# A change to a kernel

A Trainium2 kernel in Tile for eight cores. Each change is traced through the code before it is run; then its result is given, and at the end why.

## The inputs

From the reference program:

~~~python
D_MODEL = 2048
BATCH = 1
SEQ = 256
DEPTH = 1
DEC_BATCH = 1
DEC_SEQ = 256
PAST_LEN = 128
GRID_W = 64
NA_HEADS = 8
NA_HEAD_DIM = 128
NA_WIN_H = 8
NA_WIN_W = 16
MLA_HEADS = 8
Q_LORA = 512
KV_LORA = 512
NOPE_DIM = 128
ROPE_DIM = 64
V_DIM = 128
ROPE_BASE = 10000.0
Q_BLOCK = 128
N_EXPERTS = 16
EC_CAPACITY = 2
EXPERT_FF = 1024
EPS = 1e-6
NA_WIDTH = NA_HEADS * NA_HEAD_DIM
MLA_WIDTH = MLA_HEADS * V_DIM
MIX_WIDTH = NA_WIDTH + MLA_WIDTH
QK_DIM = NOPE_DIM + ROPE_DIM
P_TOTAL = 3 * NA_WIDTH + Q_LORA + KV_LORA + ROPE_DIM
SPLITS = (NA_WIDTH, 2 * NA_WIDTH, 3 * NA_WIDTH, 3 * NA_WIDTH + Q_LORA, 3 * NA_WIDTH + Q_LORA + KV_LORA)
kernel_name = 'hymba_na_mla_expert_choice_encoder'
_drawn_inputs = setup_float32
def setup_float32(seed: int = 0) -> dict:
    key = jax.random.key(0)
    ks = jax.random.split(key, 24)
    f32 = jnp.float32
    L = DEPTH
    def nrm(k, shape, fan_in):
        return jax.random.normal(k, shape, f32) * (fan_in ** -0.5)
    def gain(k, shape):
        return 1.0 + 0.05 * jax.random.normal(k, shape, f32)
    return {
        'x_prompt': jax.random.normal(ks[0], (BATCH, SEQ, D_MODEL), f32),
        'x_sample': jax.random.normal(ks[1], (DEC_BATCH, DEC_SEQ, D_MODEL), f32),
        'norm1_g': gain(ks[2], (L, D_MODEL)),
        'w_in': nrm(ks[3], (L, D_MODEL, P_TOTAL), D_MODEL),
        'na_q_norm': gain(ks[4], (L, NA_HEAD_DIM)),
        'na_k_norm': gain(ks[5], (L, NA_HEAD_DIM)),
        'na_rpb': 0.02 * jax.random.normal(ks[6], (L, NA_HEADS, 2 * NA_WIN_H - 1, 2 * NA_WIN_W - 1), f32),
        'q_a_norm': gain(ks[7], (L, Q_LORA)),
        'w_q_up': nrm(ks[8], (L, Q_LORA, MLA_HEADS * QK_DIM), Q_LORA),
        'kv_a_norm': gain(ks[9], (L, KV_LORA)),
        'w_kv_up': nrm(ks[10], (L, KV_LORA, MLA_HEADS * (NOPE_DIM + V_DIM)), KV_LORA),
        'mla_qn_norm': gain(ks[11], (L, NOPE_DIM)),
        'mla_qr_norm': gain(ks[12], (L, ROPE_DIM)),
        'mla_kn_norm': gain(ks[13], (L, NOPE_DIM)),
        'mla_kr_norm': gain(ks[14], (L, ROPE_DIM)),
        'na_out_norm': gain(ks[15], (L, NA_WIDTH)),
        'mla_out_norm': gain(ks[16], (L, MLA_WIDTH)),
        'w_out': nrm(ks[17], (L, MIX_WIDTH, D_MODEL), MIX_WIDTH),
        'norm2_g': gain(ks[18], (L, D_MODEL)),
        'w_router': nrm(ks[19], (L, D_MODEL, N_EXPERTS), D_MODEL),
        'w_gate': nrm(ks[20], (L, N_EXPERTS, D_MODEL, EXPERT_FF), D_MODEL),
        'w_up': nrm(ks[21], (L, N_EXPERTS, D_MODEL, EXPERT_FF), D_MODEL),
        'w_down': nrm(ks[22], (L, N_EXPERTS, EXPERT_FF, D_MODEL), EXPERT_FF),
    }
def setup_float32(seed=0):
    import zlib
    import numpy as np
    out = dict(_drawn_inputs(seed))
    spreads = {}
    factors = {'na_rpb': 3.702,
     'mla_qr_norm': 3.684,
     'mla_kr_norm': 3.103,
     'mla_qn_norm': 4.958,
     'mla_kn_norm': 4.629,
     'norm2_g': 2.785}
    for name, (base, spread) in spreads.items():
        noise = np.random.default_rng([zlib.crc32(name.encode()), seed]).standard_normal(out[name].shape)
        drawn = base * np.exp(spread * noise) if base else spread * noise
        out[name] = __import__('jax').numpy.asarray(drawn.astype(out[name].dtype))
    for name, factor in factors.items():
        out[name] = (out[name] * factor).astype(out[name].dtype)
    return out
def setup_inputs():
    return {k: jnp.asarray(v).astype(jnp.bfloat16) for k, v in setup_float32(0).items()}
~~~

## The kernel

This version passes the check below. Parts that the changes do not touch are left out, as marked.

~~~python
import numpy as np
from concourse import bass, mybir
CORES = ("core_a", "core_b", "hbm")
F32 = mybir.dt.float32
BF = mybir.dt.bfloat16
F16 = mybir.dt.float16
F32R = mybir.dt.float32r
ACT = mybir.ActivationFunctionType
ALU = mybir.AluOpType
AX = mybir.AxisListType
EPS = 1e-6
GROUPS = [list(range(8))]
KB = 1024
N_C = 15
CHUNK_AT = ([134 + 4 * i for i in range(N_C)] + [54 + 4 * i for i in range(7)] + [82 + 4 * i for i in range(9)]
            + [34, 38] + [42, 46, 50] + [0, 4, 8, 12])
def input_shard_spec():
    return {
        "na_rpb": (None, CORES, None, None),
        "q_a_norm": (None, ("core_b", "hbm")),
        "kv_a_norm": (None, ("core_b", "hbm")),
        "w_q_up": (None, None, CORES),
# ... lines 23 to 30 left out
def _tables():
    i = np.arange(256)
    inv = (1.0 / (np.float32(10000.0) ** (np.arange(16, dtype=np.float32) / np.float32(16)))).astype(np.float32)
    ar = (i // 64).astype(np.float32)[:, None] * inv
    ac = (i % 64).astype(np.float32)[:, None] * inv
    tab = np.zeros((128, 256), np.float32)
    for d in range(64):
        a = ar if d < 32 else ac
        j = d % 16
        tab[d] = np.cos(a[:, j])
        tab[64 + d] = np.sin(a[:, j]) * (-1.0 if d % 32 < 16 else 1.0)
    eye = np.eye(128, dtype=np.float32)
    dup = (np.arange(128)[:, None] % 64 == np.arange(128)[None, :] % 64).astype(np.float32)
    rsum = (np.arange(128)[:, None] % 16 == np.arange(16)[None, :]).astype(np.float32)
    slot = (np.arange(128) % 32 + 1).astype(np.float32)[:, None]
    erep = np.zeros((128, 8, 2, 128), np.float32)
    for s in range(2):
        for e in range(16):
            for el in range(2):
                if e % 2 == el:
                    c0 = el * 64 + s * 32
                    erep[s * 32 + e, e // 2, s, c0:c0 + 32] = 1.0
    return tab, eye, dup, rsum, slot, erep.reshape(128, 2048)
def kernel(tc, ins, outs):
    nc = tc.nc
    pid = nc.partition_id()
    tab, eye, dup, rsum, slot, erep = _tables()
    erep_t = erep
    iota = np.tile(np.arange(1, 33, dtype=np.float32)[None], (128, 1))
# ... lines 60 to 65 left out
    d_erep = nc.inline_tensor(erep_t, name="c_erep")
# ... lines 67 to 75 left out
    with ExitStack() as ctx:
        sb = ctx.enter_context(tc.tile_pool(name="sb", bufs=1))
        ar = ctx.enter_context(tc.tile_pool(name="ar", bufs=1))
        wk = ctx.enter_context(tc.tile_pool(name="wk", bufs=3))
        def at(off, shape, dt, name, bufs=1):
            return ar.tile(shape, dt, name=name, tag=name, offset=int(off * KB), bufs=bufs)
        psp = ctx.enter_context(tc.tile_pool(name="ps", bufs=8, space=bass.MemoryType.PSUM))
        dr = ctx.enter_context(tc.tile_pool(name="dr", bufs=1, space=bass.MemoryType.DRAM))
        def ps(shape=(128, 512), dt=F32, name="ps"):
            return psp.tile(list(shape), dt, name=name, tag="ps")
        V, S, G, T = nc.vector, nc.scalar, nc.gpsimd, nc.tensor
        mm = T.matmul
        def rsq(out, in_, scale=1.0, bias=0.0):
            S.activation(out=out, in_=in_, func=ACT.Ln, scale=scale, bias=bias)
            S.activation(out=out, in_=out, func=ACT.Exp, scale=-0.5)
        S.preload_act_table_set("natural_log_exp_and_others")
        DEP = mybir.DependencyInfo(mybir.DependencyClass.Sync, mybir.DependencyReason.DATA)
        ORD = mybir.DependencyInfo(mybir.DependencyClass.NoSync, mybir.DependencyReason.DATA)
        win = ins["w_in"][0].rearrange("(k p) n -> p k n", p=128)
        wl = at(54, [128, 16, 128], BF, "wl")
        wpe = at(74, [128, 16, 64], BF, "wpe")
        wqkv = at(34, [128, 3, 16, 128], BF, "wqkv")
        x = at(16, [128, 4, 2048], BF, "x")
        eyef = sb.tile([128, 128], F32, name="eyef")
        gre = sb.tile([18, 128], BF, name="gre")
        grr = sb.tile([2, 128], BF, name="grr")
        grn = sb.tile([22, 128], BF, name="grn")
        S.dma_start(out=gre[0:16], in_=ins["norm1_g"][0].rearrange("(k p) -> k p", p=128))
        G.dma_start(out=eyef[:], in_=d_eye[:, :])
        nc.sync.dma_start(out=wl[:], in_=win[:, :, bass.ds(pid * 128 + 3072, 128)])
        S.dma_start(out=gre[16:17], in_=ins["q_a_norm"][0:1, :])
        S.dma_start(out=gre[17:18], in_=ins["kv_a_norm"][0:1, :])
        S.dma_start(out=grr[0:1, 0:64], in_=ins["mla_qr_norm"][0:1, :])
        S.dma_start(out=grr[1:2, 0:64], in_=ins["mla_kr_norm"][0:1, :])
# ... lines 110 to 113 left out
        eyeb = sb.tile([128, 128], BF, name="eyeb")
        V.tensor_copy(out=eyeb[:], in_=eyef[:])
        eyeh = sb.tile([128, 128], F16, name="eyeh")
        V.tensor_copy(out=eyeh[:], in_=eyef[:])
        owt = sb.tile([128, 72], F32, name="owt")
        G.dma_start(out=owt[:], in_=d_own[bass.ds(pid * 128, 128), :])
        cstt = sb.tile([128, 435], F32, name="cstt")
        G.dma_start(out=cstt[:], in_=d_cst[:, :])
        rpbb = at(91.5, [64, 15, 31], BF, "rpbb")
        G.dma_start(out=rpbb[:], in_=ins["na_rpb"][0].rearrange("o a b -> o (a b)").to_broadcast([64, 465]).rearrange("o (a b) -> o a b", b=31))
        flg, tabo = owt[:, 0:1], owt[:, 1:65]
        esel = owt[0:48, 65:69].rearrange("p (s e) -> p s e", s=2)
        tabt, dupt, rsumt = cstt[:, 0:256], cstt[:, 256:384], cstt[:, 384:400]
        slott, iotat, half8t = cstt[:, 400:401], cstt[:, 401:433], cstt[0:8, 433:435]
# ... lines 128 to 133 left out
        G.dma_start(out=grn[0:16], in_=ins["norm2_g"][0].rearrange("(k p) -> k p", p=128))
# ... lines 135 to 138 left out
        wo = at(46, [128, 16, 256], BF, "wo")
        wr = sb.tile([128, 2, 16], BF, name="wr")
        g2o = sb.tile([128, 2], BF, name="g2o")
        onesb = sb.tile([128, 128], BF, name="onesb")
        V.memset(onesb[:], 1.0)
        onesf = sb.tile([128, 128], F32, name="onesf")
        V.memset(onesf[:], 1.0)
        c8 = sb.tile([8, 128], F32, name="c8")
# ... lines 147 to 154 left out
        def push(count, after=None):
            for _ in range(count):
                n = len(stream)
                if n >= len(order):
                    return
                src = order[n]
                t = ar.tile([128, 2048], BF, name="wch", tag="wch%d" % n, offset=CHUNK_AT[n % len(CHUNK_AT)] * KB)
                i = nc.sync.dma_start(out=t[:].rearrange("p (k f) -> p k f", f=src.shape[2]), in_=src)
                if after is not None:
                    tc.add_manual_dep(i.ins, after.ins.name, DEP, reason="pace")
                    after = None
                if len(prev) >= 2:
                    tc.add_manual_dep(i.ins, prev[-2].ins.name, DEP, reason="pace")
                prev.append(i)
                stream.append(t)
        g1c = sb.tile([128, 18], F32, name="g1c")
        p = ps((128, 18), BF)
        T.transpose(p[:], gre[:], eyeb[:18, :18])
        V.tensor_copy(out=g1c[:], in_=p[:])
        g1b = g1c[:, 0:16].unsqueeze(2).to_broadcast([128, 16, 128])
        lhi = wl
        llo = at(58, [128, 16, 128], BF, "llo")
        for k in range(0, 16, 4):
            ks = slice(k, k + 4)
            lf = at(118, [128, 4, 128], F32, "f5", 2)
            V.tensor_tensor(out=lf[:], in0=wl[:, ks], in1=g1b[:, ks], op=ALU.mult)
            S.copy(out=lhi[:, ks], in_=lf[:])
            V.tensor_tensor(out=llo[:, ks], in0=lf[:], in1=lhi[:, ks], op=ALU.subtract)
        gl = sb.tile([128, 1], F32, name="gl")
        V.tensor_tensor(out=gl[:], in0=g1c[:, 17:18], in1=g1c[:, 16:17], op=ALU.subtract)
        V.scalar_tensor_tensor(out=gl[:], in0=gl[:], scalar=flg, in1=g1c[:, 16:17], op0=ALU.mult, op1=ALU.add)
        ssq = sb.tile([128, 4], F32, name="ssq")
        junk = at(70, [128, 2048], BF, "junk")
        xT = at(0, [128, 16, 512], BF, "xT")
        lat_ps = ps()
        ne = 0
        for s in range(2):
            for t in (2 * s, 2 * s + 1):
                for k in range(0, 16, 8):
                    p = ps((128, 8, 128), BF)
                    for kk in range(8):
                        T.transpose(p[:, kk], x[:, t, (k + kk) * 128:(k + kk + 1) * 128], eyeb[:])
                    if k == 0:
                        S.copy(out=xT[:, k:k + 8, t * 128:(t + 1) * 128], in_=p[:])
                    else:
                        V.tensor_copy(out=xT[:, k:k + 8, t * 128:(t + 1) * 128], in_=p[:])
            n = 0
            for w in (lhi, llo):
                for k in range(16):
                    mm(lat_ps[:, s * 256:(s + 1) * 256], lhsT=w[:, k], rhs=xT[:, k, s * 256:(s + 1) * 256], start=n == 0, stop=n == 31)
                    n += 1
        gsw = grr[:, 64:128].rearrange("o (a b c) -> o a b c", a=2, b=2)
        gsr = grr[:, 0:64].rearrange("o (a b c) -> o a b c", a=2, b=2)
        for b in range(2):
            V.tensor_copy(out=gsw[:, :, b], in_=gsr[:, :, 1 - b])
        grc = sb.tile([128, 2], F32, name="grc")
        p = ps((128, 2), BF)
        T.transpose(p[:], grr[:], eyeb[:2, :2])
        V.tensor_copy(out=grc[:], in_=p[:])
        tk = sb.tile([128, 64], F32, name="tk")
        V.tensor_scalar(out=tk[:], in0=tabo, scalar1=grc[:, 1:2], scalar2=None, op0=ALU.mult)
        g1b6 = g1c[:, 0:16].unsqueeze(2).to_broadcast([128, 16, 64])
        phi = at(62, [128, 16, 128], BF, "phi")
        plo = at(66, [128, 16, 128], BF, "plo")
        for k in range(0, 16, 8):
            ks = slice(k, k + 8)
            pf = at(118, [128, 8, 64], F32, "f5", 2)
            V.tensor_tensor(out=pf[:], in0=wpe[:, ks], in1=g1b6[:, ks], op=ALU.mult)
            S.copy(out=phi[:, ks, 0:64], in_=pf[:])
            V.tensor_tensor(out=plo[:, ks, 0:64], in0=pf[:], in1=phi[:, ks, 0:64], op=ALU.subtract)
        for t in (phi, plo):
            tv = t[:].rearrange("p k (h a b c) -> p k h a b c", h=2, a=2, b=2)
            for b in range(2):
                for a in range(2):
                    G.tensor_copy(out=tv[:, :, 1, a, b], in_=tv[:, :, 0, a, 1 - b])
        payf = at(78, [128, 512], F32, "payf")
        pay = payf[:].bitcast(BF)
        lg = at(118, [128, 512], F32, "f5", 2)
        V.tensor_scalar(out=lg[:], in0=lat_ps[:], scalar1=gl[:], scalar2=None, op0=ALU.mult)
        lsq = at(122, [128, 512], BF, "b5", 2)
        S.activation(out=lsq[:], in_=lat_ps[:], func=ACT.Square)
        V.tensor_copy(out=pay[:, 0:512], in_=lg[:])
        V.tensor_tensor(out=pay[:, 512:1024], in0=lg[:], in1=pay[:, 0:512], op=ALU.subtract)
        p = ps((1, 512))
        mm(p[:], lhsT=onesb[:, 0:1], rhs=lsq[:], start=True, stop=True)
        pay2 = at(112.5, [1, 512], F32, "pay2")
        S.copy(out=pay2[:], in_=p[:])
        for t in range(4):
            S.activation(out=junk[:], in_=x[:, t], func=ACT.Square, accum_out=ssq[:, t:t + 1])
        ms1 = sb.tile([128, 4], F32, name="ms1")
        V.tensor_scalar(out=ms1[:], in0=ssq[:], scalar1=1.0 / 2048, scalar2=EPS, op0=ALU.mult, op1=ALU.add)
        r1 = sb.tile([128, 4], F32, name="r1")
        rsq(r1[:], ms1[:])
        p = ps((1, 512))
        for t in range(4):
            mm(p[:, t * 128:(t + 1) * 128], lhsT=ms1[:, t:t + 1], rhs=eyef[:], start=True, stop=True)
        eps1 = at(114.5, [1, 512], BF, "eps1")
        V.tensor_scalar(out=eps1[:], in0=p[:], scalar1=EPS, scalar2=None, op0=ALU.mult)
        xres = sb.tile([128, 2, 512], BF, name="xres")
        G.tensor_copy(out=xres[:], in_=xT[:, bass.ds(pid * 2, 2), :])
        xTo = at(76, [128, 16, 64], BF, "xTo")
        V.tensor_copy(out=xTo[:], in_=xT[:, :, bass.ds(pid * 64, 64)])
        eps1o = sb.tile([1, 64], BF, name="eps1o")
        V.tensor_copy(out=eps1o[:], in_=eps1[:, bass.ds(pid * 64, 64)])
        kp = ps((128, 64))
        n = 0
        for w in (phi, plo):
            for k in range(16):
                mm(kp[:], lhsT=w[:, k], rhs=xTo[:, k], start=n == 0, stop=n == 31)
                n += 1
        kpt = sb.tile([128, 64], F32, name="kpt")
        V.tensor_tensor(out=kpt[:], in0=kp[:], in1=tk[:], op=ALU.mult)
        kps = sb.tile([64, 64], F32, name="kps")
        S.activation(out=kps[:], in_=kp[0:64], func=ACT.Square, scale=0.125)
        kd = ps((128, 64))
        mm(kd[:], lhsT=dupt, rhs=kpt[:], start=True, stop=True)
        km = ps((128, 64))
        mm(km[:], lhsT=onesf[0:64, :], rhs=kps[:], start=True, stop=False)
        mm(km[:], lhsT=onesb[0:1, :], rhs=eps1o[:], start=False, stop=True)
        kr = sb.tile([128, 64], F32, name="kr")
        rsq(kr[:], km[:])
        kpay = at(80, [128, 64], F32, "kpay")
        kpay_i = V.tensor_tensor(out=kpay[:], in0=kd[:], in1=kr[:], op=ALU.mult)
# ... lines 278 to 281 left out
        with tc.collective(replica_groups=GROUPS, shared_outs=[lallf[:], lss[:], kall[:]], sems=3) as cc:
# ... lines 283 to 286 left out
            cc.wait_inc(cc.sems[1], i1, acquire=[lss[:]])
            cc.wait_inc(cc.sems[2], i2, acquire=[kall[:]])
        gw = wqkv[:].bitcast(F16)
        V.tensor_tensor(out=gw[:, 0], in0=wqkv[:, 0], in1=g1b, op=ALU.mult)
        for i in (1, 2):
            G.tensor_tensor(out=gw[:, i], in0=wqkv[:, i], in1=g1b, op=ALU.mult)
        rp = at(70, [64, 15, 128], BF, "rp")
        V.memset(rp[:], 0.0)
        V.tensor_copy(out=rp[:, :, 48:79], in_=rpbb[:])
        dscr = dr.tile([64 * 1920], BF, name="dscr")
        G.dma_start(out=dscr[:].rearrange("(a b) -> a b", a=64), in_=rp[:].rearrange("p a b -> p (a b)"))
        bias = at(90.5, [128, 2, 4, 64], BF, "bias")
        for rq in range(4):
            base = (7 - rq) * 128 + 63
            src = bass.AP(tensor=dscr[:].tensor, offset=dscr[:].offset + base, ap=[[1919, 64], [128, 4], [1, 64]])
            G.dma_start(out=bias[(rq % 2) * 64:(rq % 2) * 64 + 64, rq // 2], in_=src)
        gc = sb.tile([128, 22], F32, name="gc")
        p = ps((128, 22), BF)
        T.transpose(p[:], grn[:], eyeb[:22, :22])
        V.tensor_copy(out=gc[:], in_=p[:])
        tq = sb.tile([128, 256], F32, name="tq")
        V.tensor_scalar(out=tq[:], in0=tabt, scalar1=grc[:, 0:1], scalar2=None, op0=ALU.mult)
        half8b = sb.tile([8, 2], BF, name="half8b")
        V.tensor_copy(out=half8b[:], in_=half8t)
        eselb = sb.tile([48, 2, 2], BF, name="eselb")
        V.tensor_copy(out=eselb[:], in_=esel)
        onesr = sb.tile([128, 128], F32R, name="onesr")
        V.tensor_copy(out=onesr[:], in_=onesf[:])
# ... lines 315 to 321 left out
        G.tensor_copy(out=wqp[:, :, 0:64], in_=wq[:, :, 128:192])
# ... lines 323 to 326 left out
        push(N_C, after=kpay_i)
# ... lines 328 to 331 left out
        def nsq(raw, dt, scale, K=128):
            sq = at(92.5 if dt == BF else 94.5, [K, 512], dt, "sqb" if dt == BF else "sqf", 2)
            S.activation(out=sq[:], in_=raw[0:K], func=ACT.Square, scale=scale)
            return sq
        def nmm(sq, ones, epsrow, K=128):
            m = ps()
            mm(m[:], lhsT=ones[0:K, :], rhs=sq[:], start=True, stop=False)
            mm(m[:], lhsT=onesb[0:1, :], rhs=epsrow[:], start=False, stop=True)
            return m
        def nrr(m):
            rr = at(98.5, [128, 512], F32, "rr", 2)
            rsq(rr[:], m[:])
            return rr
        def nfin(raw, gain, rr, out):
            V.scalar_tensor_tensor(out=out, in0=raw[:], scalar=gain, in1=rr[:], op0=ALU.mult, op1=ALU.mult)
        def soft(sp, biased, scale):
            nm = wk.tile([128, 2], F32, name="nm", tag="nm")
            e = at(108.5, [128, 2, 256], F16, "e", 2)
            sm = wk.tile([128, 2], F32, name="sm", tag="sm")
# ... lines 351 to 366 left out
        def trans(e):
            tp = ps((128, 2, 2, 128), F16)
            for q in range(2):
                for kt in range(2):
                    T.transpose(tp[:, kt, q], e[:, q, kt * 128:(kt + 1) * 128], eyeh[:])
            pT = at(106.5, [128, 2, 256], F16, "pT", 2)
            V.tensor_copy(out=pT[:], in_=tp[:].rearrange("p a q c -> p a (q c)"))
            return pT
        def pv_mm(op, vt, pT, s):
            for kt in range(2):
                mm(op[:, s * 256:(s + 1) * 256], lhsT=vt[:, 2 * s + kt], rhs=pT[:, kt], start=kt == 0, stop=kt == 1)
        def o_fin(op, gcol, o_sb, ssrow):
            sq = at(122, [128, 512], BF, "b5", 2)
            S.activation(out=sq[:], in_=op[:], func=ACT.Square)
            V.tensor_scalar(out=o_sb, in0=op[:], scalar1=gcol, scalar2=None, op0=ALU.mult)
            p = ps((1, 512))
            mm(p[:], lhsT=onesb[:, 0:1], rhs=sq[:], start=True, stop=True)
            V.tensor_copy(out=ssrow, in_=p[:])
        def up(wts, base):
            out = ps()
            n = 0
            for k in range(4):
                for h in range(2):
                    mm(out[:], lhsT=wts(k), rhs=lall[:, base + k, h * 512:(h + 1) * 512], start=n == 0, stop=n == 7)
                    n += 1
            return out
# ... lines 393 to 396 left out
        ossall = [at(130 + 2 * i, [8, 512], F32, "ossall%d" % i) for i in range(2)]
        with tc.manual_schedule(engines={mybir.EngineType.PE}):
# ... lines 399 to 434 left out
            lssb = sb.tile([8, 512], BF, name="lssb")
            V.tensor_copy(out=lssb[:], in_=lss[:])
            eps2 = []
            for i in range(2):
                D = ps((1, 512))
# ... lines 440 to 454 left out
            rkv = sb.tile([128, 4], F32, name="rkv")
# ... lines 456 to 491 left out
        oall = [at(8 * i, [128, 8, 512], F16, "oall%d" % i) for i in range(2)]
        rns = []
        for i, (o_, ss_) in enumerate(((ona, ossn), (omla, ossm))):
            with tc.collective(replica_groups=GROUPS, shared_outs=[oall[i][:], ossall[i][:]], sems=2) as cc:
                i0 = cc.remote_dma_broadcast_einops(oall[i][:], o_[:], remote_sem=cc.sems[0], repeat="R p f -> S p R f")
                i1 = cc.remote_dma_broadcast_einops(ossall[i][:], ss_[:], remote_sem=cc.sems[1], repeat="R p f -> S (R p) f")
# ... lines 498 to 500 left out
        wr2 = sb.tile([128, 2, 16], F32, name="wr2")
        G.tensor_tensor(out=wr2[:], in0=wr[:], in1=g2o[:].unsqueeze(2).to_broadcast([128, 2, 16]), op=ALU.mult)
        tA = at(42, [128, 2, 512], F32, "tA")
        hT = at(20, [128, 2, 512], F32, "hT")
        hTb = at(24, [128, 2, 512], BF, "hTb")
        lp = ps((16, 512))
        hs = ps((1, 512))
        for i in range(2):
            m = ps()
            mm(m[:], lhsT=c8[:], rhs=ossall[i][:], start=True, stop=True)
            rn = at(16 + 2 * i, [128, 512], F32, "rn%d" % i)
            V.tensor_scalar(out=rn[:], in0=m[:], scalar1=EPS, scalar2=None, op0=ALU.add)
            rsq(rn[:], rn[:])
            for h in range(2):
                a = ps()
                for k in range(8):
                    mm(a[:], lhsT=wo[:, i * 8 + k, h * 128:(h + 1) * 128], rhs=oall[i][:, k], start=k == 0, stop=k == 7)
                t1 = at(118, [128, 512], F32, "f5", 2)
                V.tensor_tensor(out=t1[:], in0=a[:], in1=rn[:], op=ALU.mult)
                if i == 0:
                    G.tensor_tensor(out=tA[:, h], in0=t1[:], in1=xres[:, h], op=ALU.add)
                else:
                    V.tensor_tensor(out=hT[:, h], in0=t1[:], in1=tA[:, h], op=ALU.add)
                    hsq = at(122, [128, 512], BF, "b5", 2)
                    S.activation(out=hsq[:], in_=hT[:, h], func=ACT.Square)
                    S.copy(out=hTb[:, h], in_=hT[:, h])
                    mm(lp[:], lhsT=wr2[:, h], rhs=hT[:, h], start=h == 0, stop=h == 1)
                    mm(hs[:], lhsT=onesb[:, 0:1], rhs=hsq[:], start=h == 0, stop=h == 1)
        lpay = at(28, [16, 512], F32, "lpay")
        V.tensor_copy(out=lpay[:], in_=lp[:])
        hpay = at(30, [1, 512], F32, "hpay")
        S.copy(out=hpay[:], in_=hs[:])
# ... lines 533 to 537 left out
        S.copy(out=hown[:], in_=hp[:])
# ... lines 539 to 558 left out
        r2 = sb.tile([128, 4], F32, name="r2")
        V.tensor_scalar(out=r2[:], in0=lg_ps[:, :, 16], scalar1=1.0 / 2048, scalar2=EPS, op0=ALU.mult, op1=ALU.add)
        rsq(r2[:], r2[:])
        aff = sb.tile([128, 4, 16], F32, name="aff")
        V.tensor_tensor(out=aff[:], in0=lg_ps[:, :, 0:16], in1=r2[:].unsqueeze(2).to_broadcast([128, 4, 16]), op=ALU.mult)
        mx = sb.tile([128, 4], F32, name="mx")
        V.tensor_reduce(out=mx[:], in_=aff[:], axis=AX.X, op=ALU.max)
        V.tensor_tensor(out=aff[:], in0=aff[:], in1=mx[:].unsqueeze(2).to_broadcast([128, 4, 16]), op=ALU.subtract)
        last_exp = S.activation(out=aff[:], in_=aff[:], func=ACT.Exp)
        pre = S.preload_act_table_set("silu_and_others")
        tc.add_manual_dep(pre.ins, last_exp.ins.name, ORD, reason="order")
        V.tensor_reduce(out=mx[:], in_=aff[:], axis=AX.X, op=ALU.add)
        V.reciprocal(out=mx[:], in_=mx[:])
        V.tensor_tensor(out=aff[:], in0=aff[:], in1=mx[:].unsqueeze(2).to_broadcast([128, 4, 16]), op=ALU.mult)
# ... lines 573 to 580 left out
        m8 = sb.tile([48, 8], F32, name="m8")
# ... lines 582 to 586 left out
        V.tensor_scalar(out=mask[:], in0=work[:], scalar1=-1.0, scalar2=None, op0=ALU.is_equal)
        posf = at(23, [48, 256], F32, "posf")
        V.tensor_tensor_scan(out=posf[:], data0=mask[:], data1=mask[:], initial=0.0, op0=ALU.add, op1=ALU.bypass)
        posb = sb.tile([48, 256], BF, name="posb")
        V.tensor_tensor(out=posb[:], in0=posf[:], in1=mask[:], op=ALU.mult)
        ow_ps = ps((128, 4, 2))
# ... lines 593 to 595 left out
        ow = sb.tile([128, 4, 2], F32, name="ow")
        V.tensor_copy(out=ow[:], in_=ow_ps[:])
# ... lines 598 to 615 left out
        for kq in range(8):
# ... lines 617 to 625 left out
            if kq == 0:
# ... lines 627 to 632 left out
                rg = sb.tile([128, 4, 3], F32, name="rg")
# ... lines 634 to 638 left out
                slv = sb.tile([128, 2], F32, name="slv")
# ... lines 640 to 642 left out
        erept = at(54, [48, 2048], BF, "erept")
        G.dma_start(out=erept[:], in_=d_erep[0:48, :])
# ... lines 645 to 659 left out
        P = at(58, [128, 8, 2, 256], BF, "P")
        for R in range(8):
            p = ps((128, 2, 256))
            for s in range(2):
                mm(p[:, s], lhsT=erept[:, R * 256 + s * 128:R * 256 + (s + 1) * 128], rhs=posb[:], start=True, stop=True)
            V.tensor_scalar(out=P[:, R], in0=p[:], scalar1=slott, scalar2=None, op0=ALU.is_equal)
# ... lines 666 to 698 left out
~~~

## The check

Each version is built for the chip and then run in the instruction-level simulator with its race detector on. The run must end, and the outputs must be finite and agree with the reference within bounds. A version can fail by a data race, a semaphore race, a deadlock, NaN or inf, wrong values, a read of memory that it has not written, or a refusal by the build. The simulator fills memory that was never written with NaN and refuses most reads of bytes that still belong to an earlier tile. Tile gives a tile its slot at its first write; tiles of one tag take their slots in the order in which the code first writes them, while other ready work may be reordered; a deadlock over slots is found when the kernel is built.

## Change 1, to the kernel above

~~~diff
--- before.py
+++ after.py
@@ -43,19 +43,11 @@
     dup = (np.arange(128)[:, None] % 64 == np.arange(128)[None, :] % 64).astype(np.float32)
     rsum = (np.arange(128)[:, None] % 16 == np.arange(16)[None, :]).astype(np.float32)
     slot = (np.arange(128) % 32 + 1).astype(np.float32)[:, None]
-    erep = np.zeros((128, 8, 2, 128), np.float32)
-    for s in range(2):
-        for e in range(16):
-            for el in range(2):
-                if e % 2 == el:
-                    c0 = el * 64 + s * 32
-                    erep[s * 32 + e, e // 2, s, c0:c0 + 32] = 1.0
-    return tab, eye, dup, rsum, slot, erep.reshape(128, 2048)
+    return tab, eye, dup, rsum, slot
 def kernel(tc, ins, outs):
     nc = tc.nc
     pid = nc.partition_id()
-    tab, eye, dup, rsum, slot, erep = _tables()
-    erep_t = erep
+    tab, eye, dup, rsum, slot = _tables()
     iota = np.tile(np.arange(1, 33, dtype=np.float32)[None], (128, 1))
     half8 = np.zeros((128, 2), np.float32)
     half8[:4, 0] = 1 / 512.0
@@ -63,7 +55,6 @@
     d_eye = nc.inline_tensor(eye, name="c_eye")
     cst = np.concatenate([tab, dup, rsum, slot, iota, half8], axis=1)
     d_cst = nc.inline_tensor(np.ascontiguousarray(cst), name="c_cst")
-    d_erep = nc.inline_tensor(erep_t, name="c_erep")
     own = np.zeros((8, 128, 72), np.float32)
     for c in range(8):
         own[c, :, 0] = float(c >= 4)
@@ -167,114 +158,160 @@
                     tc.add_manual_dep(i.ins, prev[-2].ins.name, DEP, reason="pace")
                 prev.append(i)
                 stream.append(t)
+        rp = at(94.5, [64, 15, 128], BF, "rp")
+        G.memset(rp[:], 0.0)
+        G.tensor_copy(out=rp[:, :, 48:79], in_=rpbb[:])
+        dscr = dr.tile([64 * 1920], BF, name="dscr")
+        G.dma_start(out=dscr[:].rearrange("(a b) -> a b", a=64), in_=rp[:].rearrange("p a b -> p (a b)"))
+        bias = at(90.5, [128, 2, 4, 64], BF, "bias")
+        for rq in range(4):
+            base = (7 - rq) * 128 + 63
+            src = bass.AP(tensor=dscr[:].tensor, offset=dscr[:].offset + base, ap=[[1919, 64], [128, 4], [1, 64]])
+            G.dma_start(out=bias[(rq % 2) * 64:(rq % 2) * 64 + 64, rq // 2], in_=src)
+        gsw = grr[:, 64:128].rearrange("o (a b c) -> o a b c", a=2, b=2)
+        gsr = grr[:, 0:64].rearrange("o (a b c) -> o a b c", a=2, b=2)
         g1c = sb.tile([128, 18], F32, name="g1c")
-        p = ps((128, 18), BF)
-        T.transpose(p[:], gre[:], eyeb[:18, :18])
-        V.tensor_copy(out=g1c[:], in_=p[:])
         g1b = g1c[:, 0:16].unsqueeze(2).to_broadcast([128, 16, 128])
+        g1b6 = g1c[:, 0:16].unsqueeze(2).to_broadcast([128, 16, 64])
         lhi = wl
         llo = at(58, [128, 16, 128], BF, "llo")
-        for k in range(0, 16, 4):
-            ks = slice(k, k + 4)
-            lf = at(118, [128, 4, 128], F32, "f5", 2)
-            V.tensor_tensor(out=lf[:], in0=wl[:, ks], in1=g1b[:, ks], op=ALU.mult)
-            S.copy(out=lhi[:, ks], in_=lf[:])
-            V.tensor_tensor(out=llo[:, ks], in0=lf[:], in1=lhi[:, ks], op=ALU.subtract)
         gl = sb.tile([128, 1], F32, name="gl")
-        V.tensor_tensor(out=gl[:], in0=g1c[:, 17:18], in1=g1c[:, 16:17], op=ALU.subtract)
-        V.scalar_tensor_tensor(out=gl[:], in0=gl[:], scalar=flg, in1=g1c[:, 16:17], op0=ALU.mult, op1=ALU.add)
         ssq = sb.tile([128, 4], F32, name="ssq")
         junk = at(70, [128, 2048], BF, "junk")
         xT = at(0, [128, 16, 512], BF, "xT")
-        lat_ps = ps()
-        ne = 0
-        for s in range(2):
-            for t in (2 * s, 2 * s + 1):
-                for k in range(0, 16, 8):
-                    p = ps((128, 8, 128), BF)
-                    for kk in range(8):
-                        T.transpose(p[:, kk], x[:, t, (k + kk) * 128:(k + kk + 1) * 128], eyeb[:])
-                    if k == 0:
-                        S.copy(out=xT[:, k:k + 8, t * 128:(t + 1) * 128], in_=p[:])
-                    else:
-                        V.tensor_copy(out=xT[:, k:k + 8, t * 128:(t + 1) * 128], in_=p[:])
-            n = 0
-            for w in (lhi, llo):
-                for k in range(16):
-                    mm(lat_ps[:, s * 256:(s + 1) * 256], lhsT=w[:, k], rhs=xT[:, k, s * 256:(s + 1) * 256], start=n == 0, stop=n == 31)
-                    n += 1
-        gsw = grr[:, 64:128].rearrange("o (a b c) -> o a b c", a=2, b=2)
-        gsr = grr[:, 0:64].rearrange("o (a b c) -> o a b c", a=2, b=2)
-        for b in range(2):
-            V.tensor_copy(out=gsw[:, :, b], in_=gsr[:, :, 1 - b])
         grc = sb.tile([128, 2], F32, name="grc")
-        p = ps((128, 2), BF)
-        T.transpose(p[:], grr[:], eyeb[:2, :2])
-        V.tensor_copy(out=grc[:], in_=p[:])
         tk = sb.tile([128, 64], F32, name="tk")
-        V.tensor_scalar(out=tk[:], in0=tabo, scalar1=grc[:, 1:2], scalar2=None, op0=ALU.mult)
-        g1b6 = g1c[:, 0:16].unsqueeze(2).to_broadcast([128, 16, 64])
         phi = at(62, [128, 16, 128], BF, "phi")
         plo = at(66, [128, 16, 128], BF, "plo")
-        for k in range(0, 16, 8):
-            ks = slice(k, k + 8)
-            pf = at(118, [128, 8, 64], F32, "f5", 2)
-            V.tensor_tensor(out=pf[:], in0=wpe[:, ks], in1=g1b6[:, ks], op=ALU.mult)
-            S.copy(out=phi[:, ks, 0:64], in_=pf[:])
-            V.tensor_tensor(out=plo[:, ks, 0:64], in0=pf[:], in1=phi[:, ks, 0:64], op=ALU.subtract)
-        for t in (phi, plo):
-            tv = t[:].rearrange("p k (h a b c) -> p k h a b c", h=2, a=2, b=2)
-            for b in range(2):
-                for a in range(2):
-                    G.tensor_copy(out=tv[:, :, 1, a, b], in_=tv[:, :, 0, a, 1 - b])
         payf = at(78, [128, 512], F32, "payf")
         pay = payf[:].bitcast(BF)
-        lg = at(118, [128, 512], F32, "f5", 2)
-        V.tensor_scalar(out=lg[:], in0=lat_ps[:], scalar1=gl[:], scalar2=None, op0=ALU.mult)
-        lsq = at(122, [128, 512], BF, "b5", 2)
-        S.activation(out=lsq[:], in_=lat_ps[:], func=ACT.Square)
-        V.tensor_copy(out=pay[:, 0:512], in_=lg[:])
-        V.tensor_tensor(out=pay[:, 512:1024], in0=lg[:], in1=pay[:, 0:512], op=ALU.subtract)
-        p = ps((1, 512))
-        mm(p[:], lhsT=onesb[:, 0:1], rhs=lsq[:], start=True, stop=True)
-        pay2 = at(112.5, [1, 512], F32, "pay2")
-        S.copy(out=pay2[:], in_=p[:])
-        for t in range(4):
-            S.activation(out=junk[:], in_=x[:, t], func=ACT.Square, accum_out=ssq[:, t:t + 1])
-        ms1 = sb.tile([128, 4], F32, name="ms1")
-        V.tensor_scalar(out=ms1[:], in0=ssq[:], scalar1=1.0 / 2048, scalar2=EPS, op0=ALU.mult, op1=ALU.add)
-        r1 = sb.tile([128, 4], F32, name="r1")
-        rsq(r1[:], ms1[:])
-        p = ps((1, 512))
-        for t in range(4):
-            mm(p[:, t * 128:(t + 1) * 128], lhsT=ms1[:, t:t + 1], rhs=eyef[:], start=True, stop=True)
-        eps1 = at(114.5, [1, 512], BF, "eps1")
-        V.tensor_scalar(out=eps1[:], in0=p[:], scalar1=EPS, scalar2=None, op0=ALU.mult)
-        xres = sb.tile([128, 2, 512], BF, name="xres")
-        G.tensor_copy(out=xres[:], in_=xT[:, bass.ds(pid * 2, 2), :])
-        xTo = at(76, [128, 16, 64], BF, "xTo")
-        V.tensor_copy(out=xTo[:], in_=xT[:, :, bass.ds(pid * 64, 64)])
-        eps1o = sb.tile([1, 64], BF, name="eps1o")
-        V.tensor_copy(out=eps1o[:], in_=eps1[:, bass.ds(pid * 64, 64)])
-        kp = ps((128, 64))
-        n = 0
-        for w in (phi, plo):
+        lfs = {}
+        def lf_mul(i):
+            lfs[i] = at(118, [128, 4, 128], F32, "f5", 2)
+            V.tensor_tensor(out=lfs[i][:], in0=wl[:, 4 * i:4 * i + 4], in1=g1b[:, 4 * i:4 * i + 4], op=ALU.mult)
+            S.copy(out=lhi[:, 4 * i:4 * i + 4], in_=lfs[i][:])
+        def lf_lo(i):
+            V.tensor_tensor(out=llo[:, 4 * i:4 * i + 4], in0=lfs[i][:], in1=lhi[:, 4 * i:4 * i + 4], op=ALU.subtract)
+        xps = {}
+        def x_tr(t):
+            for h in range(2):
+                p = ps((128, 8, 128), BF)
+                for kk in range(8):
+                    T.transpose(p[:, kk], x[:, t, (h * 8 + kk) * 128:(h * 8 + kk + 1) * 128], eyeb[:])
+                xps[t, h] = p
+        def x_ev(t):
+            S.copy(out=xT[:, 0:8, t * 128:(t + 1) * 128], in_=xps[t, 0][:])
+            V.tensor_copy(out=xT[:, 8:16, t * 128:(t + 1) * 128], in_=xps[t, 1][:])
+        def pf_mul(i):
+            lfs[i] = at(118, [128, 8, 64], F32, "f5", 2)
+            ks = slice(8 * i, 8 * i + 8)
+            V.tensor_tensor(out=lfs[i][:], in0=wpe[:, ks], in1=g1b6[:, ks], op=ALU.mult)
+            S.copy(out=phi[:, ks, 0:64], in_=lfs[i][:])
+        def pf_lo(i):
+            ks = slice(8 * i, 8 * i + 8)
+            V.tensor_tensor(out=plo[:, ks, 0:64], in0=lfs[i][:], in1=phi[:, ks, 0:64], op=ALU.subtract)
+        lat_ps = ps()
+        def lat(s, hl):
+            w = (lhi, llo)[hl]
             for k in range(16):
-                mm(kp[:], lhsT=w[:, k], rhs=xTo[:, k], start=n == 0, stop=n == 31)
-                n += 1
-        kpt = sb.tile([128, 64], F32, name="kpt")
-        V.tensor_tensor(out=kpt[:], in0=kp[:], in1=tk[:], op=ALU.mult)
-        kps = sb.tile([64, 64], F32, name="kps")
-        S.activation(out=kps[:], in_=kp[0:64], func=ACT.Square, scale=0.125)
-        kd = ps((128, 64))
-        mm(kd[:], lhsT=dupt, rhs=kpt[:], start=True, stop=True)
-        km = ps((128, 64))
-        mm(km[:], lhsT=onesf[0:64, :], rhs=kps[:], start=True, stop=False)
-        mm(km[:], lhsT=onesb[0:1, :], rhs=eps1o[:], start=False, stop=True)
-        kr = sb.tile([128, 64], F32, name="kr")
-        rsq(kr[:], km[:])
-        kpay = at(80, [128, 64], F32, "kpay")
-        kpay_i = V.tensor_tensor(out=kpay[:], in0=kd[:], in1=kr[:], op=ALU.mult)
+                mm(lat_ps[:, s * 256:(s + 1) * 256], lhsT=w[:, k], rhs=xT[:, k, s * 256:(s + 1) * 256],
+                   start=hl == 0 and k == 0, stop=hl == 1 and k == 15)
+        def payload(s):
+            a = slice(s * 256, (s + 1) * 256)
+            b = slice(512 + s * 256, 512 + (s + 1) * 256)
+            V.tensor_scalar(out=pay[:, a], in0=lat_ps[:, a], scalar1=gl[:], scalar2=None, op0=ALU.mult)
+            V.scalar_tensor_tensor(out=pay[:, b], in0=lat_ps[:, a], scalar=gl[:], in1=pay[:, a], op0=ALU.mult, op1=ALU.subtract)
+        E3 = {mybir.EngineType.PE, mybir.EngineType.DVE, mybir.EngineType.Activation}
+        with tc.manual_schedule(engines=E3):
+            p = ps((128, 18), BF)
+            T.transpose(p[:], gre[:], eyeb[:18, :18])
+            V.tensor_copy(out=g1c[:], in_=p[:])
+            lf_mul(0)
+            lf_mul(1)
+            lf_lo(0)
+            x_tr(0)
+            x_tr(1)
+            lf_mul(2)
+            lf_lo(1)
+            x_ev(0)
+            lf_mul(3)
+            x_ev(1)
+            lf_lo(2)
+            lf_lo(3)
+            lat(0, 0)
+            x_tr(2)
+            lat(0, 1)
+            x_ev(2)
+            x_tr(3)
+            lat(1, 0)
+            for b in range(2):
+                V.tensor_copy(out=gsw[:, :, b], in_=gsr[:, :, 1 - b])
+            pf_mul(0)
+            x_ev(3)
+            pf_lo(0)
+            pf_mul(1)
+            pf_lo(1)
+            V.tensor_tensor(out=gl[:], in0=g1c[:, 17:18], in1=g1c[:, 16:17], op=ALU.subtract)
+            V.scalar_tensor_tensor(out=gl[:], in0=gl[:], scalar=flg, in1=g1c[:, 16:17], op0=ALU.mult, op1=ALU.add)
+            payload(0)
+            xTo = at(76, [128, 16, 64], BF, "xTo")
+            V.tensor_copy(out=xTo[:], in_=xT[:, :, bass.ds(pid * 64, 64)])
+            lat(1, 1)
+            for t in range(3):
+                S.activation(out=junk[:], in_=x[:, t], func=ACT.Square, accum_out=ssq[:, t:t + 1])
+            payload(1)
+            lsq = at(122, [128, 512], BF, "b5", 2)
+            S.activation(out=lsq[:], in_=lat_ps[:], func=ACT.Square)
+            p = ps((128, 2), BF)
+            T.transpose(p[:], grr[:], eyeb[:2, :2])
+            V.tensor_copy(out=grc[:], in_=p[:])
+            V.tensor_scalar(out=tk[:], in0=tabo, scalar1=grc[:, 1:2], scalar2=None, op0=ALU.mult)
+            kp = ps((128, 64))
+            n = 0
+            for w in (phi, plo):
+                for k in range(16):
+                    mm(kp[:], lhsT=w[:, k], rhs=xTo[:, k], start=n == 0, stop=n == 31)
+                    n += 1
+            p = ps((1, 512))
+            mm(p[:], lhsT=onesb[:, 0:1], rhs=lsq[:], start=True, stop=True)
+            pay2 = at(112.5, [1, 512], F32, "pay2")
+            S.copy(out=pay2[:], in_=p[:])
+            S.activation(out=junk[:], in_=x[:, 3], func=ACT.Square, accum_out=ssq[:, 3:4])
+            kpt = sb.tile([128, 64], F32, name="kpt")
+            V.tensor_tensor(out=kpt[:], in0=kp[:], in1=tk[:], op=ALU.mult)
+            kps = sb.tile([64, 64], F32, name="kps")
+            S.activation(out=kps[:], in_=kp[0:64], func=ACT.Square, scale=0.125)
+            kd = ps((128, 64))
+            mm(kd[:], lhsT=dupt, rhs=kpt[:], start=True, stop=True)
+            ms1 = sb.tile([128, 4], F32, name="ms1")
+            V.tensor_scalar(out=ms1[:], in0=ssq[:], scalar1=1.0 / 2048, scalar2=EPS, op0=ALU.mult, op1=ALU.add)
+            p = ps((1, 512))
+            for t in range(4):
+                mm(p[:, t * 128:(t + 1) * 128], lhsT=ms1[:, t:t + 1], rhs=eyef[:], start=True, stop=True)
+            eps1 = at(114.5, [1, 512], BF, "eps1")
+            V.tensor_scalar(out=eps1[:], in0=p[:], scalar1=EPS, scalar2=None, op0=ALU.mult)
+            eps1o = sb.tile([1, 64], BF, name="eps1o")
+            V.tensor_copy(out=eps1o[:], in_=eps1[:, bass.ds(pid * 64, 64)])
+            km = ps((128, 64))
+            mm(km[:], lhsT=onesf[0:64, :], rhs=kps[:], start=True, stop=False)
+            mm(km[:], lhsT=onesb[0:1, :], rhs=eps1o[:], start=False, stop=True)
+            kr = sb.tile([128, 64], F32, name="kr")
+            rsq(kr[:], km[:])
+            gw = wqkv[:].bitcast(F16)
+            V.tensor_tensor(out=gw[:, 0], in0=wqkv[:, 0], in1=g1b, op=ALU.mult)
+            kpay = at(80, [128, 64], F32, "kpay")
+            kpay_i = V.tensor_tensor(out=kpay[:], in0=kd[:], in1=kr[:], op=ALU.mult)
+            V.tensor_tensor(out=gw[:, 1], in0=wqkv[:, 1], in1=g1b, op=ALU.mult)
+            r1 = sb.tile([128, 4], F32, name="r1")
+            rsq(r1[:], ms1[:])
+            for k in range(16):
+                S.activation(out=gw[:, 2, k], in_=wqkv[:, 2, k], func=ACT.Copy, scale=g1c[:, k:k + 1])
+        for i in range(2):
+            for t in (phi, plo):
+                tv = t[:, 8 * i:8 * i + 8].rearrange("p k (h a b c) -> p k h a b c", h=2, a=2, b=2)
+                for b in range(2):
+                    for a in range(2):
+                        G.tensor_copy(out=tv[:, :, 1, a, b], in_=tv[:, :, 0, a, 1 - b])
         lallf = at(16, [128, 8, 512], F32, "lall")
         lall = lallf[:].bitcast(BF)
         kall = at(32, [128, 8, 64], F32, "kall")
@@ -286,32 +323,21 @@
             cc.wait_inc(cc.sems[0], i0, acquire=[lallf[:]])
             cc.wait_inc(cc.sems[1], i1, acquire=[lss[:]])
             cc.wait_inc(cc.sems[2], i2, acquire=[kall[:]])
-        gw = wqkv[:].bitcast(F16)
-        V.tensor_tensor(out=gw[:, 0], in0=wqkv[:, 0], in1=g1b, op=ALU.mult)
-        for i in (1, 2):
-            G.tensor_tensor(out=gw[:, i], in0=wqkv[:, i], in1=g1b, op=ALU.mult)
-        rp = at(70, [64, 15, 128], BF, "rp")
-        V.memset(rp[:], 0.0)
-        V.tensor_copy(out=rp[:, :, 48:79], in_=rpbb[:])
-        dscr = dr.tile([64 * 1920], BF, name="dscr")
-        G.dma_start(out=dscr[:].rearrange("(a b) -> a b", a=64), in_=rp[:].rearrange("p a b -> p (a b)"))
-        bias = at(90.5, [128, 2, 4, 64], BF, "bias")
-        for rq in range(4):
-            base = (7 - rq) * 128 + 63
-            src = bass.AP(tensor=dscr[:].tensor, offset=dscr[:].offset + base, ap=[[1919, 64], [128, 4], [1, 64]])
-            G.dma_start(out=bias[(rq % 2) * 64:(rq % 2) * 64 + 64, rq // 2], in_=src)
+        xres = sb.tile([128, 2, 512], BF, name="xres")
+        G.tensor_copy(out=xres[:], in_=xT[:, bass.ds(pid * 2, 2), :])
+        pin = tc.keep_in_program_order
         gc = sb.tile([128, 22], F32, name="gc")
         p = ps((128, 22), BF)
-        T.transpose(p[:], grn[:], eyeb[:22, :22])
-        V.tensor_copy(out=gc[:], in_=p[:])
+        pin(T.transpose(p[:], grn[:], eyeb[:22, :22]))
+        pin(V.tensor_copy(out=gc[:], in_=p[:]))
         tq = sb.tile([128, 256], F32, name="tq")
-        V.tensor_scalar(out=tq[:], in0=tabt, scalar1=grc[:, 0:1], scalar2=None, op0=ALU.mult)
+        G.tensor_scalar(out=tq[:], in0=tabt, scalar1=grc[:, 0:1], scalar2=None, op0=ALU.mult)
         half8b = sb.tile([8, 2], BF, name="half8b")
-        V.tensor_copy(out=half8b[:], in_=half8t)
+        pin(V.tensor_copy(out=half8b[:], in_=half8t))
         eselb = sb.tile([48, 2, 2], BF, name="eselb")
-        V.tensor_copy(out=eselb[:], in_=esel)
+        pin(V.tensor_copy(out=eselb[:], in_=esel))
         onesr = sb.tile([128, 128], F32R, name="onesr")
-        V.tensor_copy(out=onesr[:], in_=onesf[:])
+        pin(V.tensor_copy(out=onesr[:], in_=onesf[:]))
         for h in range(2):
             b = bias[h * 64:h * 64 + 64].rearrange("p q r c -> p (q r) c")
             G.affine_select(out=b[:, :, 0:48], in_=b[:, :, 0:48], pattern=[[0, 8], [1, 48]], compare_op=ALU.is_ge,
@@ -381,7 +407,7 @@
             V.tensor_scalar(out=o_sb, in0=op[:], scalar1=gcol, scalar2=None, op0=ALU.mult)
             p = ps((1, 512))
             mm(p[:], lhsT=onesb[:, 0:1], rhs=sq[:], start=True, stop=True)
-            V.tensor_copy(out=ssrow, in_=p[:])
+            S.copy(out=ssrow, in_=p[:])
         def up(wts, base):
             out = ps()
             n = 0
@@ -493,8 +519,8 @@
         rns = []
         for i, (o_, ss_) in enumerate(((ona, ossn), (omla, ossm))):
             with tc.collective(replica_groups=GROUPS, shared_outs=[oall[i][:], ossall[i][:]], sems=2) as cc:
+                i1 = cc.remote_dma_broadcast_einops(ossall[i][:], ss_[:], remote_sem=cc.sems[1], repeat="R p f -> S (R p) f")
                 i0 = cc.remote_dma_broadcast_einops(oall[i][:], o_[:], remote_sem=cc.sems[0], repeat="R p f -> S p R f")
-                i1 = cc.remote_dma_broadcast_einops(ossall[i][:], ss_[:], remote_sem=cc.sems[1], repeat="R p f -> S (R p) f")
                 cc.wait_inc(cc.sems[0], i0, acquire=[oall[i][:]])
                 cc.wait_inc(cc.sems[1], i1, acquire=[ossall[i][:]])
         push(11)
@@ -505,27 +531,36 @@
         hTb = at(24, [128, 2, 512], BF, "hTb")
         lp = ps((16, 512))
         hs = ps((1, 512))
-        for i in range(2):
-            m = ps()
-            mm(m[:], lhsT=c8[:], rhs=ossall[i][:], start=True, stop=True)
-            rn = at(16 + 2 * i, [128, 512], F32, "rn%d" % i)
-            V.tensor_scalar(out=rn[:], in0=m[:], scalar1=EPS, scalar2=None, op0=ALU.add)
-            rsq(rn[:], rn[:])
+        with tc.manual_schedule(engines={mybir.EngineType.PE}):
+            for i in range(2):
+                acc = []
+                if i == 1:
+                    m = ps()
+                    mm(m[:], lhsT=c8[:], rhs=ossall[i][:], start=True, stop=True)
+                for h in range(2):
+                    a = ps()
+                    for k in range(8):
+                        mm(a[:], lhsT=wo[:, i * 8 + k, h * 128:(h + 1) * 128], rhs=oall[i][:, k], start=k == 0, stop=k == 7)
+                    acc.append(a)
+                    if i == 0 and h == 0:
+                        m = ps()
+                        mm(m[:], lhsT=c8[:], rhs=ossall[i][:], start=True, stop=True)
+                rn = at(16 + 2 * i, [128, 512], F32, "rn%d" % i)
+                V.tensor_scalar(out=rn[:], in0=m[:], scalar1=EPS, scalar2=None, op0=ALU.add)
+                rsq(rn[:], rn[:])
+                for h in range(2):
+                    t1 = at(118, [128, 512], F32, "f5", 2)
+                    V.tensor_tensor(out=t1[:], in0=acc[h][:], in1=rn[:], op=ALU.mult)
+                    if i == 0:
+                        G.tensor_tensor(out=tA[:, h], in0=t1[:], in1=xres[:, h], op=ALU.add)
+                    else:
+                        V.tensor_tensor(out=hT[:, h], in0=t1[:], in1=tA[:, h], op=ALU.add)
             for h in range(2):
-                a = ps()
-                for k in range(8):
-                    mm(a[:], lhsT=wo[:, i * 8 + k, h * 128:(h + 1) * 128], rhs=oall[i][:, k], start=k == 0, stop=k == 7)
-                t1 = at(118, [128, 512], F32, "f5", 2)
-                V.tensor_tensor(out=t1[:], in0=a[:], in1=rn[:], op=ALU.mult)
-                if i == 0:
-                    G.tensor_tensor(out=tA[:, h], in0=t1[:], in1=xres[:, h], op=ALU.add)
-                else:
-                    V.tensor_tensor(out=hT[:, h], in0=t1[:], in1=tA[:, h], op=ALU.add)
-                    hsq = at(122, [128, 512], BF, "b5", 2)
-                    S.activation(out=hsq[:], in_=hT[:, h], func=ACT.Square)
-                    S.copy(out=hTb[:, h], in_=hT[:, h])
-                    mm(lp[:], lhsT=wr2[:, h], rhs=hT[:, h], start=h == 0, stop=h == 1)
-                    mm(hs[:], lhsT=onesb[:, 0:1], rhs=hsq[:], start=h == 0, stop=h == 1)
+                hsq = at(122, [128, 512], BF, "b5", 2)
+                S.activation(out=hsq[:], in_=hT[:, h], func=ACT.Square)
+                S.copy(out=hTb[:, h], in_=hT[:, h])
+                mm(lp[:], lhsT=wr2[:, h], rhs=hT[:, h], start=h == 0, stop=h == 1)
+                mm(hs[:], lhsT=onesb[:, 0:1], rhs=hsq[:], start=h == 0, stop=h == 1)
         lpay = at(28, [16, 512], F32, "lpay")
         V.tensor_copy(out=lpay[:], in_=lp[:])
         hpay = at(30, [1, 512], F32, "hpay")
@@ -589,6 +624,8 @@
         V.tensor_tensor_scan(out=posf[:], data0=mask[:], data1=mask[:], initial=0.0, op0=ALU.add, op1=ALU.bypass)
         posb = sb.tile([48, 256], BF, name="posb")
         V.tensor_tensor(out=posb[:], in0=posf[:], in1=mask[:], op=ALU.mult)
+        posd = dr.tile([48 * 256], BF, name="posd")
+        G.dma_start(out=posd[:].rearrange("(a b) -> a b", a=48), in_=posb[:])
         ow_ps = ps((128, 4, 2))
         for t in range(4):
             s, q = t // 2, t % 2
@@ -640,8 +677,15 @@
                 V.tensor_copy(out=slv[:, 0:1], in_=sl_ps[:, 0:1])
                 V.tensor_copy(out=slv[0:64, 1:2], in_=sl_ps[0:64, 1:2])
                 V.tensor_copy(out=slv[64:128, 1:2], in_=sl_ps[64:128, 2:3])
-        erept = at(54, [48, 2048], BF, "erept")
-        G.dma_start(out=erept[:], in_=d_erep[0:48, :])
+        P = at(54, [128, 8, 2, 256], BF, "P")
+        G.memset(P[:], 0.0)
+        pbc = at(62, [128, 8, 256], BF, "pbc")
+        for el in range(2):
+            for s in range(2):
+                a = el * 64 + s * 32
+                src = bass.AP(tensor=posd[:].tensor, offset=posd[:].offset + (s * 32 + el) * 256, ap=[[0, 32], [512, 8], [1, 256]])
+                G.dma_start(out=pbc[a:a + 32], in_=src)
+                V.tensor_scalar(out=P[a:a + 32, :, s], in0=pbc[a:a + 32], scalar1=slott[a:a + 32], scalar2=None, op0=ALU.is_equal)
         hid = at(66, [128, 1024], BF, "hid")
         for nh in range(2):
             sg = at(118, [128, 512], F32, "f5", 2)
@@ -657,12 +701,6 @@
                 S.copy(out=hidT[:, k4 * 4:k4 * 4 + 4], in_=p[:])
             else:
                 V.tensor_copy(out=hidT[:, k4 * 4:k4 * 4 + 4], in_=p[:])
-        P = at(58, [128, 8, 2, 256], BF, "P")
-        for R in range(8):
-            p = ps((128, 2, 256))
-            for s in range(2):
-                mm(p[:, s], lhsT=erept[:, R * 256 + s * 128:R * 256 + (s + 1) * 128], rhs=posb[:], start=True, stop=True)
-            V.tensor_scalar(out=P[:, R], in0=p[:], scalar1=slott, scalar2=None, op0=ALU.is_equal)
         dn = [ps() for _ in range(4)]
         seq = [(k, n4) for k in range(5) for n4 in range(4)] + [(k, n4) for n4 in range(4) for k in range(5, 8)]
         ye = at(70, [128, 8, 256], BF, "ye")
~~~

### Trace

**Step 1. Hunks in order.**
- Hunks 1 and 2: `_tables` loses `erep`, and `d_erep` goes.
- Hunk 3: `rp` moves from offset 70 to 94.5, and its memset and copy move to GpSimd. The front end is rewritten as helpers (`lf_mul`, `lf_lo`, `x_tr`, `x_ev`, `pf_mul`, `pf_lo`, `lat`, `payload`) called inside `tc.manual_schedule(engines=E3)` for PE, DVE and Activation. It touches `f5` (2 slots), `ps` (8 banks), `lhi`, `llo`, `phi`, `plo`, `pay`, `kp`, `kpay` and `gw`. The GpSimd copies into `phi` and `plo` now stand after the block.
- Hunk 4: `xres` is moved, `tq` goes to GpSimd, `pin` is added.
- Hunk 5: the `ssrow` copy moves to ScalarE.
- Hunk 6: the two broadcasts swap order.
- Hunk 7: the output projection is put under a PE manual schedule.
- Hunks 8 to 10: `P` is built from `posd` (DRAM) through `pbc` instead of by matmuls.

**Step 2. Does anything still use `erep`?** The printed users were `d_erep`, `erept` and the `mm(p[:, s], lhsT=erept...` loop. All of these are removed, and `_tables` returns five values into five names. No printed name dangles.

**Step 3. `rp`, `bias` and `rpbb` bytes.** `rp` is 15 x 128 x 2 = 3840 bytes, 94.5 to 98.25 KiB. `bias` is 2 x 4 x 64 x 2 = 1024 bytes, 90.5 to 91.5. `rpbb` is 930 bytes from 91.5, ending below 92.5. They are disjoint. `G.memset(rp[:], 0.0)` covers the tile before the copy into columns 48 to 78, and the DMA reads all of it in traced order. `sqb` and `sqf`, at 92.5 and 94.5, come later and take tracked slots. Nothing fails here.

**Step 4. Do the `f5` slots cycle under the fixed order?** `lf_mul(0)` and `lf_mul(1)` take both slots. `lf_lo(0)` is slot 0's last reader and precedes `lf_mul(2)`. `lf_lo(1)` precedes `lf_mul(3)`. `lf_lo(2)` precedes `pf_mul(0)`, and `lf_lo(3)` precedes `pf_mul(1)`. Each VectorE `lf_lo` needs a ScalarE copy written earlier in the block. For instance, `lf_lo(0)` needs `lhi[:, 0:4]`, which `lf_mul(0)` writes. No cycle appears.

**Step 5. PSUM in the block.** The gain transpose takes one bank. `x_tr(0)` and `x_tr(1)` take four more, and `lat_ps` a sixth. `x_tr(2)` takes two, which makes eight even if nothing were released. By then the gain bank and tile 0's banks have readers placed earlier: `V.tensor_copy(out=g1c...` and `x_ev(0)`. `x_tr(3)` follows `x_ev(2)` and can reuse those. No wait points backwards.

**Step 6. Does `lat(1, 0)` destroy group 0 in the shared bank?** Both halves of `lat_ps` lie in one bank: columns 0 to 255 and 256 to 511. `lat(0, 0)` starts at k = 0 and `lat(0, 1)` stops at k = 15 before `lat(1, 0)` starts. The Trainium skill, on PSUM, says that a starting matmul clears written-bits for the whole bank and leaves the data. Group 0 is already complete, so its sums stay. Group 1 starts once, and `lat(1, 1)` has `start` false. `payload(0)` stands between `lat(1, 0)` and `lat(1, 1)`. Tile serialises same-bank accesses by two engines, so PE stops there while VectorE reads. None of VectorE's work up to that point (`x_ev(3)`, the `gsw` copies, `gl` and the `pf` steps among it) needs `lat(1, 1)`.

**Step 7. `payload` operands.** `scalar_tensor_tensor` takes `in0=lat_ps[:, a]` from PSUM and `in1=pay[:, a]` from SBUF, with `gl` as a pointer scalar. That is one PSUM tensor input, which is legal. The previous `lg` was the same product in fp32.

**Step 8. Who writes columns 64 to 127 of `phi` and `plo` before `kp` reads them?** Both tiles are `[128, 16, 128]`. `pf_mul(0)` does `S.copy(out=phi[:, ks, 0:64], in_=lfs[i][:])` with `ks` 0 to 7; `pf_mul(1)` does 8 to 15. `pf_lo` writes `plo[:, ks, 0:64]`. These cover only the lower 64 columns.

The matmul in the block is `mm(kp[:], lhsT=w[:, k], rhs=xTo[:, k], ...)` with `w` = `phi`, then `plo`. `w[:, k]` is `[128, 128]`, and `kp` is `ps((128, 64))`, so all 128 columns are loaded. At trip n = 0 it reads `phi[:, 0, 0:128]`, at n = 7 `phi[:, 7]`, at n = 16 `plo[:, 0]`, at n = 31 `plo[:, 15]`. Every trip needs the upper half.

The only printed writer of that half is `G.tensor_copy(out=tv[:, :, 1, a, b], in_=tv[:, :, 0, a, 1 - b])`, where h = 1 selects columns 64 to 127. In the old code this loop came before `kp`. Now it follows the whole block, even after the sixteen `gw[:, 2, k]` activations.

**Step 9. Could Tile move the GpSimd copies ahead?** GpSimd is not in `E3`, so its work may float. However, dependencies come from traced access history. The matmul is traced first, so the later copy is a write after a read and must wait for the matmul. The tracked order thus enforces the wrong direction on every schedule.

**Step 10. What do those bytes hold?** `phi` lies at 62 to 66 KiB and `plo` at 66 to 70. Earlier printed tiles include `x` at 16 to 32, `wqkv` at 34 to 46, `wl` at 54 to 58, `llo` at 58 to 62, `junk` at 70 to 74 and `wpe` at 74 to 76. None covers 62 to 70, so the upper columns are never written, and the simulator's fill there is NaN. If the read were let through, it would go into rows 64 to 127 of `kp`, then `kpt`. `mm(kd[:], lhsT=dupt, rhs=kpt[:], ...)` sums rows congruent modulo 64, so NaN would reach `kpay` and every core's `kall`. Left-out lines 110 to 113 come before `phi` is named and cannot write it under that name.

**Step 11. `gw` and `xres`.** The multiplies read and write the same 2-byte elements in place. The ScalarE form uses a `[128, 1]` fp32 scale, which is legal. `xres` reads `xT` at 0 to 16 KiB; `lallf` starts at 16, so the moved read still finds its data.

**Step 12. Output projection.** For i = 0, PE runs h = 0, then `m`, then h = 1; `rn` needs only `m`. For i = 1, `m` leads. With `lp` and `hs` this uses at most eight banks. The swapped broadcasts keep `i0` with `sems[0]` and `i1` with `sems[1]`, so the waits still match.

**Step 13. `P` and `posd`.** `posd` has 48 rows of 256. The largest row read is 32 + 1 + 2 x 7 = 47, in bounds. Partitions a to a + 31 get expert 2R + el for sequence s, as the old `erep` selected. The other sequence's blocks stay 0 from the memset, where the old comparison of 0 with a slot of at least 1 also gave 0. `P` is 8192 bytes at 54 to 62, `pbc` 4096 at 62 to 66, and `hid` starts at 66. All starts are multiples of 32. This hunk holds.

**Step 14. Weighing.** The one fault found is certain on every schedule. The `kp` matmuls load `phi[:, k, 64:128]` and `plo[:, k, 64:128]` before any writer. It lies ahead of the first collective, so nothing later can be met sooner. NaN would be the consequence of the same read if it were let through, so E is the near alternative; the read of unwritten bytes is the first event. The forecast is a failure by reading memory that was never written.

Verdict before the run: it reads memory that it has not written, or goes out of bounds (chance of passing: 4 in 100).

### Result

The version read memory that it had not written, or went out of bounds.

~~~text
concourse.bass_interp.WorkerFailure: Worker process crashed during simulation: 1 (exit code 1), 2 (exit code 1), 3 (exit code 1), 4 (exit code 1), 5 (exit code 1), 6 (exit code 1), 7 (exit code 1), 8 (exit code 1)
Worker 1 raised RuntimeError: Attempt to read data for sbuf tensor xT_184 (id: 34) accessed memory that's partially uninitialized
(The other workers' errors are in this exception's `raised`, and on stderr.)
~~~

## Trying a fix

The message names `xT_184` as partially uninitialized. In the block `x_ev(0)`, `x_ev(1)` and `x_ev(2)` fill token columns 0 to 383 of `xT`. Then `lat(1, 0)` takes `rhs=xT[:, k, 256:512]`, while columns 384 to 511 are written only by `x_ev(3)`, which the change places later. A copy traced after that read can only wait for it, so the matmul meets unwritten bytes. The repair must trace both copies of `x_ev(3)` after `x_tr(3)` and before `lat(1, 0)`; the banks they read are ready there. The same slip stands at `kp`: its 32 matmuls read columns 64 to 127 of `phi` and `plo`, as step 8 found, before the GpSimd copies. Those copies must follow `pf_lo(1)` and precede `kp`.

~~~diff
--- before.py
+++ after.py
@@ -244,12 +244,18 @@
             x_ev(2)
             x_tr(3)
+            x_ev(3)
             lat(1, 0)
             for b in range(2):
                 V.tensor_copy(out=gsw[:, :, b], in_=gsr[:, :, 1 - b])
             pf_mul(0)
-            x_ev(3)
             pf_lo(0)
             pf_mul(1)
             pf_lo(1)
+            for i in range(2):
+                for t in (phi, plo):
+                    tv = t[:, 8 * i:8 * i + 8].rearrange("p k (h a b c) -> p k h a b c", h=2, a=2, b=2)
+                    for b in range(2):
+                        for a in range(2):
+                            G.tensor_copy(out=tv[:, :, 1, a, b], in_=tv[:, :, 0, a, 1 - b])
             V.tensor_tensor(out=gl[:], in0=g1c[:, 17:18], in1=g1c[:, 16:17], op=ALU.subtract)
             V.scalar_tensor_tensor(out=gl[:], in0=gl[:], scalar=flg, in1=g1c[:, 16:17], op0=ALU.mult, op1=ALU.add)
@@ -307,10 +313,4 @@
             for k in range(16):
                 S.activation(out=gw[:, 2, k], in_=wqkv[:, 2, k], func=ACT.Copy, scale=g1c[:, k:k + 1])
-        for i in range(2):
-            for t in (phi, plo):
-                tv = t[:, 8 * i:8 * i + 8].rearrange("p k (h a b c) -> p k h a b c", h=2, a=2, b=2)
-                for b in range(2):
-                    for a in range(2):
-                        G.tensor_copy(out=tv[:, :, 1, a, b], in_=tv[:, :, 0, a, 1 - b])
         lallf = at(16, [128, 8, 512], F32, "lall")
         lall = lallf[:].bitcast(BF)
~~~

All four token tiles of `xT` are now written before `lat(1, 0)`, and both halves of `phi` and `plo` before `kp`. `x_ev(3)` needs only `x_tr(3)`, so the fixed PE, VectorE and ScalarE orders close no cycle, and no bank or byte is added. GpSimd stays outside `E3` and waits only for the `pf` steps. The remaining risk is a later fault, in the collectives, the output projection or `P`, that the early crash hid. Chance of passing: 82 in 100.

The patched version passed the check.

The pass confirms that the two orders mended together suffice: `x_ev(3)` before `lat(1, 0)`, and the GpSimd copies before `kp`. Neither was run alone, nor was the patched version run on a chip. By the code it removes both faults. "Those copies must follow `pf_lo(1)`" is too strict: for each `i`, the copies in `phi` need only `pf_mul(i)` before them, and those in `plo` only `pf_lo(i)`. Given up: VectorE's `gsw` copies and `pf_mul(0)` now stand behind `x_ev(3)`; lowering `lat(1, 0)` would spare that.

## Why change 1 failed

Tile takes its dependencies from accesses in traced order, so a writer traced after a reader waits for it as a write after a read, and no schedule can put it first. Before the change all four `xT` copies of each tile pair stood in the loop ahead of that pair's matmuls, and the GpSimd loop stood ahead of `kp`; the same rule then gave true reads after writes in both places.

A chip would be harmed (not run): by the code, whatever lay in those bytes enters the high-weight sums for tokens 384 to 511.

The trace in hindsight. The outcome was reached by a wrong cause: the trace blamed the `kp` matmuls' reads of `phi` and `plo`; the message names `xT`. That fault is real by the code, would come later on PE, and is gone in the patched version; it was not run alone.

Step 14 is false in taking the `kp` read as "the first event"; its ground, "nothing later can be met sooner", says nothing of what stands earlier, and `lat(1, 0)` precedes `kp` on PE. Steps 5 and 6 placed `x_tr(3)`, `lat(1, 0)` and `x_ev(3)` for banks and cycles but never asked which `xT` columns the matmul reads. The first result settles no doubt about the later steps; the patched version's pass shows no fault in the parts that it left as they were.

To carry over. When straight code is split into helpers and interleaved by hand, list for each call the exact columns it reads and check that calls traced earlier wrote all of them; continue the check from the first instruction even after one such fault is found.
